# A change to a kernel

A Trainium2 kernel in Tile for eight cores. Each change is traced through the code before it is run; then its result is given, and at the end why.

## The inputs

From the reference program:

~~~python
D_MODEL = 1024
BATCH = 1
SEQ = 1024
DEPTH = 2
N_META = 16
NORM_EPS = 1e-6
SSM_D_INNER = 2 * D_MODEL
SSM_HEAD_DIM = 64
SSM_HEADS = SSM_D_INNER // SSM_HEAD_DIM
SSM_GROUPS = 4
SSM_HEADS_PER_GROUP = SSM_HEADS // SSM_GROUPS
SSM_STATE = 128
SSM_CONV = 4
SSM_CHUNK = 256
SSM_CONV_DIM = SSM_D_INNER + 2 * SSM_GROUPS * SSM_STATE
SSM_IN_DIM = SSM_D_INNER + SSM_CONV_DIM + SSM_HEADS
SB_HEAD_DIM = 64
SB_HEADS = D_MODEL // SB_HEAD_DIM
SB_WIDTH = SB_HEADS * SB_HEAD_DIM
SB_Q_BLOCK = 128
D_FF = 256 * ((8 * D_MODEL // 3 + 255) // 256)
FFN_CONV = 3
kernel_name = 'hybrid_ssd_stickbreaking_yoco'
_drawn_inputs = setup_float32
def setup_float32(seed: int = 0) -> dict:
    key = jax.random.key(0)
    ks = jax.random.split(key, 32)
    n_a = DEPTH // 2
    n_b = DEPTH - n_a
    f32 = jnp.float32
    def nrm(k, shape, scale):
        return jax.random.normal(k, shape, f32) * scale
    def gain(k, shape):
        return 1.0 + 0.02 * jax.random.normal(k, shape, f32)
    dt0 = jnp.exp(jax.random.uniform(ks[6], (n_a, SSM_HEADS), f32, np.log(1e-3), np.log(1e-1)))
    dt_bias = dt0 + jnp.log(-jnp.expm1(-dt0))
    return {
        'x': jax.random.normal(ks[0], (BATCH, SEQ, D_MODEL), f32),
        'meta_tokens': nrm(ks[1], (N_META, D_MODEL), 1.0),
        'ssd_norm': gain(ks[2], (n_a, D_MODEL)),
        'ssd_w_in': nrm(ks[3], (n_a, D_MODEL, SSM_IN_DIM), D_MODEL ** -0.5),
        'ssd_conv_w': nrm(ks[4], (n_a, SSM_CONV, SSM_CONV_DIM), SSM_CONV ** -0.5),
        'ssd_conv_b': nrm(ks[5], (n_a, SSM_CONV_DIM), 0.02),
        'ssd_dt_bias': dt_bias,
        'ssd_a_log': jnp.log(jax.random.uniform(ks[7], (n_a, SSM_HEADS), f32, 1.0, 16.0)),
        'ssd_d_skip': jax.random.uniform(ks[8], (n_a, SSM_HEADS), f32, 0.5, 1.5),
        'ssd_gate_norm': gain(ks[9], (n_a, SSM_D_INNER)),
        'ssd_w_out': nrm(ks[10], (n_a, SSM_D_INNER, D_MODEL), SSM_D_INNER ** -0.5),
        'kv_norm': gain(ks[11], (D_MODEL,)),
        'w_kv': nrm(ks[12], (D_MODEL, 2 * SB_WIDTH), D_MODEL ** -0.5),
        'sb_norm': gain(ks[13], (n_b, D_MODEL)),
        'sb_w_q': nrm(ks[14], (n_b, D_MODEL, SB_WIDTH), D_MODEL ** -0.5),
        'sb_w_o': nrm(ks[15], (n_b, SB_WIDTH, D_MODEL), SB_WIDTH ** -0.5),
        'ffn_norm': gain(ks[16], (DEPTH, D_MODEL)),
        'ffn_w_up': nrm(ks[17], (DEPTH, D_MODEL, 2 * D_FF), D_MODEL ** -0.5),
        'ffn_conv_w': nrm(ks[18], (DEPTH, FFN_CONV, 2 * D_FF), FFN_CONV ** -0.5),
        'ffn_conv_b': nrm(ks[19], (DEPTH, 2 * D_FF), 0.02),
        'ffn_w_down': nrm(ks[20], (DEPTH, D_FF, D_MODEL), D_FF ** -0.5),
        'final_norm': gain(ks[21], (D_MODEL,)),
    }
def setup_float32(seed=0):
    import zlib
    import numpy as np
    out = dict(_drawn_inputs(seed))
    spreads = {}
    factors = {'ssd_gate_norm': 3.409,
     'kv_norm': 6.223,
     'sb_norm': 8.0,
     'ffn_norm': 3.678,
     'ffn_conv_b': 3.706,
     'final_norm': 2.754}
    for name, (base, spread) in spreads.items():
        noise = np.random.default_rng([zlib.crc32(name.encode()), seed]).standard_normal(out[name].shape)
        drawn = base * np.exp(spread * noise) if base else spread * noise
        out[name] = jnp.asarray(drawn.astype(out[name].dtype))
    for name, factor in factors.items():
        out[name] = (out[name] * factor).astype(out[name].dtype)
    return out
def setup_inputs():
    return {k: jnp.asarray(v).astype(jnp.bfloat16) for k, v in setup_float32(0).items()}
~~~

## The kernel

This version passes the check below. Parts that the changes do not touch are left out, as marked.

~~~python
import concourse.bass as bass
from concourse import mybir
BF = mybir.dt.bfloat16
HF = mybir.dt.float16
F32 = mybir.dt.float32
I32 = mybir.dt.int32
A = mybir.AluOpType
F = mybir.ActivationFunctionType
AX = mybir.AxisListType
G8 = [list(range(8))]
ALL = ("core_a", "core_b", "hbm")
T = 1040
EPS = 1e-6
PIECES = [(0, 272), (272, 256), (528, 256), (784, 128), (912, 128)]
NP = len(PIECES)
LP = NP - 1
CH = [(0, 16)] + [(16 + 128 * i, 128) for i in range(8)]
# ... lines 18 to 33 left out
class Drv:
    LAT = 0.15
# ... lines 36 to 42 stand in the diff
    def add(self, gen, w=0.0, t=None):
        if t is None:
            t = self.cur.t if self.cur else 0.0
        self.tasks.append(Task(gen, w, t))
# ... lines 47 to 53 left out
        self.cur = k
# ... lines 55 to 60 left out
    def run(self):
        fresh = list(self.tasks)
# ... lines 63 to 65 left out
        while self.tasks:
            best = None
            again = False
            for k in sorted(self.tasks, key=lambda k: k.w):
# ... lines 70 to 94 left out
                e, c, tab = r[0], r[1], r[2]
# ... lines 96 to 110 left out
            e, c, tab, nd, tok = k.req
# ... lines 112 to 120 left out
def op(e, c, tab=None, nd=False, tok=None):
    return (e, c, tab, nd, tok)
def acq(n, m=1):
    return ("acq", n, m)
def kernel(tc, ins, outs):
    nc = tc.nc
    out = outs[0]
    V, S, P, TE = nc.vector, nc.scalar, nc.gpsimd, nc.tensor
    from contextlib import ExitStack
    with ExitStack() as es:
        wp = es.enter_context(tc.sbuf_pool(name="wp", bufs=1, side="left"))
        kp = es.enter_context(tc.sbuf_pool(name="kp", bufs=2, side="left"))
        sp1c = tc.sbuf_pool(name="sp1", bufs=2, side="left")
        sp2c = tc.sbuf_pool(name="sp2", bufs=2, side="right")
        pools = {"sp1": sp1c.__enter__(), "sp2": sp2c.__enter__()}
        sp = pools["sp1"]
        pp = es.enter_context(tc.psum_pool(name="pp", bufs=1))
        def ps_mm():
            return pp.tile([128, 512], F32, name="ps_mm", tag="mm", bufs=3)
        def ps_aux():
# ... lines 141 to 147 stand in the diff
        for t in prms:
            V.memset(t[:], 0.0)
        rows = {}
        nrow = [0, 0, 0]
        def prow(key, src, n, w=128, ti=2, eng=None):
            r0 = nrow[ti]
            (eng or nc.sync).dma_start(out=prms[ti][r0:r0 + n, 0:w], in_=src)
            rows[key] = (ti, r0)
            nrow[ti] += n
        cw, cb = ins["ssd_conv_w"][0], ins["ssd_conv_b"]
        wi = ins["ssd_w_in"][0].rearrange("(k p) n -> p k n", p=128)
        win = sp.tile([128, 8, 772], BF, name="win", bufs=1)
        uT = sp.tile([128, 8, T], HF, name="uT", bufs=1)
        xbig = [wp.tile([128, 6528], HF, name="xbig", tag="big", bufs=4)[:, 0:5120].bitcast(BF).rearrange("p (c f) -> p c f", c=5) for _ in range(2)]
        xall = [xbig[c // 5][:, c % 5, :] for c in range(9)]
        def ldx(c0):
            nc.sync.dma_start(out=xbig[c0 // 5][:, c0 % 5:c0 % 5 + 2, :], in_=x[0, 128 * (c0 - 1):128 * (c0 + 1), :].rearrange("(c p) f -> p c f", p=128))
# ... lines 165 to 191 stand in the diff
        for t, nm in ((dtb, "ssd_dt_bias"), (alog, "ssd_a_log"), (dsk, "ssd_d_skip")):
            nc.sync.dma_start(out=t[:], in_=ins[nm][:, bass.ds(pid_sp * 4, 4)].to_broadcast([128, 4]))
        ldw(0, 256, pid_sp * 256)
# ... lines 195 to 207 stand in the diff
            prow("gq", ins["sb_norm"][0].rearrange("(k p) -> k p", p=128), 8)
            assert nrow[2] <= 128
        wout = wp.tile([128, 16, 128], BF, name="wout")
        def after(dst, src):
            V.tensor_copy(dst, src)
        wup, wdn = [], []
        def load_wout():
# ... lines 215 to 239 stand in the diff
        tri = wp.tile([128, 128], F32, name="tri")
        P.affine_select(out=tri[:], in_=idf[:], compare_op=A.is_ge, fill=0.0, base=0, pattern=[[1, 128]], channel_multiplier=-1)
        P.affine_select(out=idf[:], in_=tri[:], compare_op=A.is_ge, fill=0.0, base=0, pattern=[[-1, 128]], channel_multiplier=1)
        idb = wp.tile([128, 128], BF, name="idb")
        V.tensor_copy(idb[:], idf[:])
        idh = wp.tile([128, 128], HF, name="idh")
# ... lines 246 to 257 left out
        V.tensor_add(sel[:], sel[:], idf[:, 72:108])
        prmT = [wp.tile([128, 128], F32, name=f"prmT{i}") for i in range(3)]
        def prm_ready(i, n):
            ptb = ps_aux()[:].bitcast(BF)
            TE.transpose(ptb[:, 0:128], prms[i][:], idb[:])
            V.tensor_copy(prmT[i][:, 0:n], ptb[:, 0:n])
# ... lines 264 to 270 stand in the diff
        def prm_task(i, n):
            yield op("PE", 0.1, tok=("aux", 1))
            ptb = ps_aux()[:].bitcast(BF)
            TE.transpose(ptb[:, 0:128], prms[i][:], idb[:])
            yield op("DVE", 0.1)
            V.tensor_copy(prmT[i][:, 0:n], ptb[:, 0:n])
            D.rel("aux")
            D.fire(evp[i])
        class Stage:
# ... lines 280 to 282 left out
            def enter(self, dsts):
                assert len(dsts) == self.n
                self.cm = tc.collective(replica_groups=G8, shared_outs=dsts, sems=max(len(dsts), 44 if self is stg[0] else 0), stream=self.stream)
# ... lines 286 to 289 left out
            def send(self, dst, src, pat, us, ev):
                sem = self.cc.sems[self.i]
                self.i += 1
                n = self.cc.remote_dma_broadcast_einops(dst, src, remote_sem=sem, repeat=pat)
# ... lines 294 to 299 left out
        def ssbuf(name, fs):
            return [wp.tile([128, 8 * f], F32, name=f"{name}{p}")[:].rearrange("p (r f) -> p r f", r=8) for p, f in enumerate(fs)]
# ... lines 302 to 320 left out
            v = halves(lambda: wp.tile([128, 2176], HF, name=name, tag="ua", bufs=6), 2176, 1)
            return [v(p).rearrange("p (r f) -> p r f", r=8) for p in range(NP)]
        stg = [Stage(14, "a"), Stage(8, "b"), Stage(13, "a"), Stage(9, "b"), Stage(9, "a"), Stage(12, "b")]
        B = {}
# ... lines 325 to 364 left out
        def sumsq(sq_tiles, chunks, t0, eps, out):
# ... lines 366 to 368 left out
            for i, c in enumerate(chunks):
                q0, q = CH[c]
# ... lines 371 to 379 left out
            D.rel("aux")
        def rbroadcast(rcols, chunks):
            ps = ps_aux()
# ... lines 383 to 389 stand in the diff
        ev_u = [Ev() for _ in range(9)]
        ev_hT, ev_ld, ev_ldu = Ev(), {0: Ev(), 1: Ev()}, {0: Ev(), 1: Ev()}
        ev_win = {g: Ev() for g in "abcdz"}
# ... lines 393 to 415 stand in the diff
            for k in range(8):
                TE.transpose(pst[:, k, 0:q], xn[0:q, k * 128:(k + 1) * 128], idh[0:q, 0:q])
            D.rel("xn")
            if c % 3 == 2:
                yield op("ACT", 0.95)
                S.copy(uT[:, :, q0:q0 + q], pst[:, :, 0:q])
            else:
                yield op("DVE", 0.62)
                V.tensor_copy(uT[:, :, q0:q0 + q], pst[:, :, 0:q])
            D.rel("aux")
            D.fire(ev_u[c])
        def win_task(g):
# ... lines 428 to 436 stand in the diff
        def hT_task():
            yield ev_u[8]
            yield op("PE", 0.1, tok=("aux", 1))
            psx = ps_aux()[:].bitcast(BF)
            TE.transpose(psx[:, 0:16], xo[0:16, 0, :], idb[0:16, 0:16])
# ... lines 442 to 452 left out
        sp2 = pools["sp2"]
# ... lines 454 to 466 left out
        are = wp.tile([128, 36], F32, name="are")
        arow = wp.tile([128, 128], BF, name="arow")
        ev_dt, ev_arow = Ev(), Ev()
        def dt_task():
            yield ev_win["d"]
            for c in range(9):
                q0, q = CH[c]
                yield ev_u[c]
                yield op("PE", 0.25, None, True, ("aux", 1) if c == 0 else None)
                if c == 0:
                    psd = ps_aux()
# ... lines 478 to 488 stand in the diff
            S.activation(dte[:], dtx[:], F.Abs)
# ... lines 490 to 512 stand in the diff
            S.activation(dend[:], dend[:], F.Exp)
            D.fire(ev_dt)
# ... lines 515 to 521 stand in the diff
        ev_raw = [[Ev() for _ in range(4)] for _ in range(NP)]
        ev_xc = [[Ev() for _ in range(4)] for _ in range(NP)]
        ev_z = [Ev(2) for _ in range(NP)]
        ev_in = Ev(6 * NP)
        def silu_half(dst, ps, n, half, bias=None):
            yield acq("th")
            yield op("ACT", 0.06 + n * 0.00083, "exp")
            th = sp2.tile([128, 272], HF, name="th", tag="th", bufs=3)
            if bias is None:
                S.activation(th[:, 0:n], ps[:, 0:n], F.Tanh)
                yield op("DVE", 0.05 + n * 0.00118)
# ... lines 533 to 539 stand in the diff
            D.rel("th")
        def in_task(p, j):
            t0, n = PIECES[p]
# ... lines 543 to 575 left out
        def cd_task():
            yield evp[1]
            yield op("DVE", 0.1)
            for i in range(4):
                V.tensor_scalar(cbh[:, i:i + 1], pc(f"cb{i}"), 0.5, None, A.mult)
            for i in range(4):
                for k in range(4):
                    yield op("DVE", 0.14)
                    V.tensor_scalar(cdg[:, i, k, :], idb[:], pc(f"cw{i}", k), None, A.mult)
                D.fire(ev_cd[i])
# ... lines 586 to 594 left out
        def chunk_a(c):
            q0, q = CH[c]
            p = piece_of[c]
            tok = slice(q0, q0 + q)
            yield ev_dt
            for i in range(3):
# ... lines 601 to 607 stand in the diff
                TE.transpose(ptx[0:q, j * 128:(j + 1) * 128], xc[j][:, tok], idh[:])
            TE.transpose(ptx[0:q, 256:384], xc[2][:, tok], idh[:])
            yield op("DVE", 0.34)
            xdt = sp2.tile([128, 4, 64], HF, name="xdt", tag="xdt", bufs=3)
            V.tensor_tensor(xdt[0:q], ptx[0:q, 0:256].rearrange("p (e f) -> p e f", e=4), dt[0:q, c, :].unsqueeze(2).to_broadcast([q, 4, 64]), A.mult)
# ... lines 613 to 641 left out
        def chunk_b(c):
            q0, q = CH[c]
            p = piece_of[c]
            tok = slice(q0, q0 + q)
            yield ev_arow
            yield ev_xc[p][2]
            yield ev_xc[p][3]
# ... lines 649 to 655 stand in the diff
            for e in range(4):
                ce = c * 4 + e
                TE.matmul(bc[:, e, 0:q], sel[0:108, ce:ce + 1].to_broadcast([108, 128]), arow[0:108, 0:q], start=(e == 0), stop=True, skip_group_check=True)
            TE.matmul(bank[0:q, 0:q], xc[2][:, tok], xc[3][:, tok], start=True, stop=True)
# ... lines 660 to 676 left out
            D.rel("aux")
            yield op("DVE", 0.35)
            Gm = sp2.tile([128, 4, 128], HF, name="Gm", tag="Gm", bufs=3)
            V.tensor_tensor(Gm[0:q, :, 0:q], M[0:q, :, 0:q], cbm[0:q, 0:q].unsqueeze(1).to_broadcast([q, 4, q]), A.mult)
            yield ev_x[c]
# ... lines 682 to 688 stand in the diff
                TE.matmul(o, xdts[c][0:q, e, :], Gm[0:q, e, 0:q], start=True, stop=(c == 0))
                if c > 0:
                    TE.matmul(o, Sh[c - 1][:, e * 64:(e + 1) * 64], Ce[:, e, 0:q], start=False, stop=True)
# ... lines 692 to 706 left out
        def gate(p):
            t0, n = PIECES[p]
            chs = PCH[p]
            nch = len(chs)
# ... lines 711 to 713 left out
            sq = sp2.tile([128, 2, 272], HF, name="sqy", tag="sqy")
            yield op("ACT", 0.55)
            S.activation(sq[:, :, 0:n], yz[:, :, t0:t0 + n], F.Square, scale=512.0 ** -0.5)
            ss = kp.tile([128, nch], F32, name="ssg", tag=f"ssg{nch}")
# ... lines 718 to 721 left out
            stg[0 if p < 4 else 1].send(sg, ss[:], "R p f -> S p R f", 0.05, e)
            yield e
            yield evp[2]
            yield op("DVE", 0.1)
# ... lines 726 to 734 stand in the diff
            for j in range(2):
                V.scalar_tensor_tensor(hg[:, j, :], yz[:, j, t0:t0 + n], pc(f"gate{j}"), pr[:, 0:n], A.mult, A.mult)
            D.rel("aux")
            yield op("POOL", 0.1)
            te = stg[0 if p < 4 else 1].send(B["ya"][p], hg, "R p j f -> S p R j f", us_of(2.9, n), ev_g[p])
# ... lines 740 to 742 left out
        def send_h(p, gain, k, ssn, un, ev):
            t0, n = PIECES[p]
            chs = PCH[p]
            nch = len(chs)
            yield acq("sq")
            sq = kp.tile([128, 272], HF, name="sqh", tag="sqh", bufs=3)
            yield op("ACT", 0.31)
            S.activation(sq[:, 0:n], hT[:, t0:t0 + n], F.Square, scale=1.0 / 32)
            ss = kp.tile([128, nch], F32, name="ssh", tag=f"ssh{nch}", bufs=3)
# ... lines 752 to 756 left out
            stg[k].send(sg, ss[:], "R p f -> S p R f", 0.05, e)
            yield e
            yield op("DVE", 0.1)
# ... lines 760 to 768 stand in the diff
            if gain is None:
                V.tensor_tensor(uo[:, 0:n], hT[:, t0:t0 + n], pr[:, 0:n], A.mult)
            else:
                V.scalar_tensor_tensor(uo[:, 0:n], hT[:, t0:t0 + n], gain, pr[:, 0:n], A.mult, A.mult)
            D.rel("aux")
# ... lines 774 to 776 left out
        def w_out(p):
            t0, n = PIECES[p]
# ... lines 779 to 802 left out
        def pool2():
# ... lines 804 to 814 left out
            def parts():
# ... lines 816 to 828 left out
            for k in range(8):
                yield op("DVE", 0.3)
                V.tensor_scalar(wq16[:, k, 0, :], wq[:, k, 0, :], pc("gq", k), None, A.mult)
                V.tensor_scalar(wq16[:, k, 1:3, :], wq[:, k, 1:3, :], pc("gkv", k), None, A.mult)
            D.fire(ev_wq)
        ev_up = [[[Ev() for _ in range(6)] for _ in range(NP)] for _ in range(2)]
        ev_upd = [[Ev(6) for _ in range(NP)] for _ in range(2)]
# ... lines 836 to 848 stand in the diff
            cwk = lambda k: pc(f"fw{jj}", (l * 3 + k) * 2 + h, 1, w_)
# ... lines 850 to 856 stand in the diff
                yield ev_up[l][p - 1][j]
            yield op("DVE", 0.1 + n * 0.0012)
            V.scalar_tensor_tensor(t[0:w_, 0:n], upb[j][0:w_, 1 + t0:1 + t0 + n], cwk(1), t[0:w_, 0:n], A.mult, A.add)
            yield op("DVE", 0.1 + n * 0.0012)
            o = ap1.tile([128, 272], HF, name="fco", tag="fco", bufs=6)
            V.scalar_tensor_tensor(o[0:w_, 0:n], upb[j][0:w_, t0:t0 + n], cwk(0), t[0:w_, 0:n], A.mult, A.add)
            hold[h] = o
# ... lines 864 to 870 stand in the diff
            yield evp[2]
            yield acq("fp")
            hold = {}
            e = Ev(2)
# ... lines 875 to 895 stand in the diff
            D.fire(ev)
        def ffn(l, p):
            t0, n = PIECES[p]
# ... lines 899 to 906 left out
            yield op("POOL", 0.1)
            te = stg[k].send(B[f"ha{l}"][p], hidbox[0], "R p j f -> S p R j f", us_of(4.4, n), ev_ha[l][p])
            D.rel("hid", te)
# ... lines 910 to 923 stand in the diff
            if l == 0:
                yield from send_h(p, None, 2, "sg3", "hs", ev_us["q"][p])
            else:
                yield from final(p)
# ... lines 928 to 930 left out
        def qk_task(p, m):
            t0, n = PIECES[p]
            yield ev_us["q"][p]
            yield ev_wq
            ua = B["hs"][p]
# ... lines 936 to 949 left out
        def v_task(c):
            q0, q = CH[c]
            p = piece_of[c]
            t0, n = PIECES[p]
            yield ev_us["q"][p]
            yield ev_wq
            ua = B["hs"][p]
# ... lines 957 to 964 left out
        def at_unit(c, hd, po, ev):
            q0, q = CH[c]
            p = piece_of[c]
            L = q0 + q
# ... lines 969 to 972 left out
            parts = [(CH[nb][0], L, list(range(nb, c + 1)))] + ([(0, CH[nb][0], list(range(nb)))] if nb else [])
# ... lines 974 to 994 left out
            wt = ap2.tile([128, T], HF, name="wt", tag="wt")
            subs = []
            for i, (lo, hi, bs) in enumerate(parts):
# ... lines 998 to 1007 left out
                fp = max(D.eng["POOL"], t2) + 0.1 + 0.002 * n
# ... lines 1009 to 1011 left out
                g.tensor_tensor(wt[0:q, lo:hi], keep[0:q, lo + 1:hi + 1], keep[0:q, lo:hi], A.subtract)
                subs.append(D.cur.t)
            D.rel("kp")
            yield acq("wT")
            wT = ap2.tile([128, 9, 128], HF, name="wT", tag="wT")
# ... lines 1017 to 1023 stand in the diff
                    TE.transpose(ptw[0:kn, b - bs[0], 0:q], wt[0:q, k0:k0 + kn], idh[0:q, 0:q])
                yield op("ACT", (0.2 if bs[0] == 0 else 0.05) + len(bs) * 0.107)
                if bs[0] == 0:
                    S.copy(wT[0:16, 0, 0:q], ptw[0:16, 0, 0:q])
                    if len(bs) > 1:
                        S.copy(wT[:, 1:len(bs), 0:q], ptw[:, 1:len(bs), 0:q])
                else:
                    S.copy(wT[:, bs[0]:bs[0] + len(bs), 0:q], ptw[:, 0:len(bs), 0:q])
# ... lines 1032 to 1038 stand in the diff
                TE.matmul(po[hp, 0:q], vt[0:kn, b, hp], wT[0:kn, b, 0:q], start=(i == 0), stop=(i == c))
            D.rel("wT")
# ... lines 1041 to 1043 left out
        def at_chunk(c):
            q0, q = CH[c]
            p = piece_of[c]
            t0, n = PIECES[p]
# ... lines 1048 to 1064 left out
            po = ps_aux()
# ... lines 1066 to 1076 left out
        def w_o(p):
            t0, n = PIECES[p]
# ... lines 1079 to 1092 left out
        def final(p):
# ... lines 1094 to 1099 left out
            fh = kp.tile([128, 256], HF, name="fh", tag="fh")
            V.tensor_scalar(fh[:, 0:m], hT[:, f0:f0 + m], pc("gfin"), None, A.mult)
            sq = kp.tile([128, 272], HF, name="sqh", tag="sqh", bufs=3)
            yield op("ACT", 0.09 + m * 0.00085)
            S.activation(sq[:, 0:m], hT[:, f0:f0 + m], F.Square, scale=1.0 / 32)
            ss = kp.tile([128, nf], F32, name="ssh", tag=f"ssh{nf}", bufs=3)
# ... lines 1106 to 1130 left out
            fo = pools["ap2"].tile([128, T + 1], F32, name="fo", tag="keep", bufs=4)[:, 0:1024].bitcast(BF).rearrange("p (a f) -> p a f", a=2)
            o0 = f0 - 16
            for i in range(nf):
                fsrc = B["fa"][p][:, i].rearrange("p r f -> p (r f)")
                if nf == 2 and i == 0:
                    yield op("ACT", 0.95, None, True)
                    S.activation(fo[:, i, :], fsrc, F.Copy, scale=r[:, i:i + 1])
                else:
                    yield op("DVE", 0.5)
                    V.tensor_scalar(fo[:, i, :], fsrc, r[:, i:i + 1], None, A.mult)
# ... lines 1141 to 1150 stand in the diff
            for dst in parts:
                yield op("DVE", 0.07)
                V.tensor_copy(dst, onesf[0:1, 0:1])
                D.dma = max(D.dma, D.cur.t + 1.0) + us
                D.cur.t += gap
        def late():
            yield ev_u[8]
            late_params()
# ... lines 1159 to 1183 stand in the diff
        D.add(prm_task(2, 128), 2.0, 30.0)
        D.add(stages(), 0.0)
        for p in range(NP):
            for i, j in enumerate((2, 3, 4, 5, 0, 1)):
# ... lines 1188 to 1208 left out
~~~

## The check

Each version is built for the chip and then run in the instruction-level simulator with its race detector on. The run must end, and the outputs must be finite and agree with the reference within bounds. A version can fail by a data race, a semaphore race, a deadlock, NaN or inf, wrong values, a read of memory that it has not written, or a refusal by the build. The simulator fills memory that was never written with NaN and refuses most reads of bytes that still belong to an earlier tile. Tile gives a tile its slot at its first write; tiles of one tag take their slots in the order in which the code first writes them, while other ready work may be reordered; a deadlock over slots is found when the kernel is built.

## Change 1, to the kernel above

~~~diff
--- before.py
+++ after.py
@@ -36,7 +36,7 @@
     def __init__(self, tokens):
         self.eng = {"PE": 0.0, "ACT": 0.0, "DVE": 0.0, "POOL": 0.0}
         self.dma = 0.0
-        self.tab = None
+        self.tab = "exp"
         self.tasks = []
         self.tok = {k: [0.0] * n for k, n in tokens.items()}
         self.cur = None
@@ -141,7 +141,6 @@
             return pp.tile([128, 512], F32, name="ps_aux", tag="aux", bufs=5)
         pid_sp = nc.sync.partition_id()
         pid_v = nc.vector.partition_id()
-        pid_act = nc.scalar.partition_id()
         es.enter_context(tc.manual_schedule(engines={mybir.EngineType.PE, mybir.EngineType.Activation, mybir.EngineType.DVE, mybir.EngineType.Pool}))
         x = ins["x"]
         prms = [wp.tile([128, 128], BF, name=f"prm{i}") for i in range(3)]
@@ -165,27 +164,34 @@
         SPE = nc.sync
         def ldw(lo, hi, src):
             SPE.dma_start(out=win[:, :, lo:hi], in_=wi[:, :, bass.ds(src, hi - lo)])
-        for j in range(2):
-            prow(f"cw{j}", cw[:, bass.ds(pid_act * 256 + j * 128, 128)], 4, ti=1, eng=S)
-        prow("cw2", cw[:, bass.ds((pid_act // 2) * 128 + 2048, 128)], 4, ti=1, eng=S)
-        prow("cw3", cw[:, bass.ds((pid_act // 2) * 128 + 2560, 128)], 4, ti=1, eng=S)
-        prow("cb", cb[0, bass.ds(pid_act * 256, 256)].rearrange("(j n) -> j n", j=2), 2, ti=1, eng=S)
-        prow("cb2", cb[:, bass.ds((pid_act // 2) * 128 + 2048, 128)], 1, ti=1, eng=S)
-        prow("cb3", cb[:, bass.ds((pid_act // 2) * 128 + 2560, 128)], 1, ti=1, eng=S)
         SPE.dma_start(out=xall[0][0:16, :], in_=ins["meta_tokens"][:, :])
         ldx(1)
         prow("gin", ins["ssd_norm"][0].rearrange("(k p) -> k p", p=128), 8, ti=0)
         ldw(256, 512, pid_sp * 256 + 2048)
         ldx(3)
+        g_sp = pid_sp // 2
+        def prow2(keys, src, n):
+            r0 = nrow[1]
+            if n == 1:
+                nc.sync.dma_start(out=prms[1][r0:r0 + 2, :], in_=src[:, 0, :])
+            else:
+                for j in range(2):
+                    nc.sync.dma_start(out=prms[1][r0 + n * j:r0 + n * j + n, :], in_=src[j])
+            for j in range(2):
+                rows[keys[j]] = (1, r0 + n * j)
+            nrow[1] += 2 * n
+        prow2(("cw0", "cw1"), cw[:, bass.ds(pid_sp * 256, 256)].rearrange("k (j n) -> j k n", j=2), 4)
+        prow2(("cw2", "cw3"), cw[:, 2048:3072].rearrange("k (j m) -> j k m", j=2)[:, :, bass.ds(g_sp * 128, 128)], 4)
+        prow2(("cb0", "cb1"), cb[:, bass.ds(pid_sp * 256, 256)].rearrange("k (j n) -> j k n", j=2), 1)
+        prow2(("cb2", "cb3"), cb[:, 2048:3072].rearrange("k (j m) -> j k m", j=2)[:, :, bass.ds(g_sp * 128, 128)], 1)
         ldw(512, 640, (pid_sp // 2) * 128 + 4096)
         ldw(640, 768, (pid_sp // 2) * 128 + 4608)
         ldx(5)
         ldw(768, 772, pid_sp * 4 + 5120)
         ldx(7)
         prow("gate", ins["ssd_gate_norm"][0, bass.ds(pid_sp * 256, 256)].rearrange("(j n) -> j n", j=2), 2, ti=2)
-        for nm in ("cb", "gate"):
-            ti, r0 = rows[nm]
-            rows[nm + "0"], rows[nm + "1"] = (ti, r0), (ti, r0 + 1)
+        ti, r0 = rows["gate"]
+        rows["gate0"], rows["gate1"] = (ti, r0), (ti, r0 + 1)
         dtb = wp.tile([128, 4], BF, name="dtb")
         alog = wp.tile([128, 4], BF, name="alog")
         dsk = wp.tile([128, 4], BF, name="dsk")
@@ -195,13 +201,14 @@
         xo = sp.tile([128, 9, 128], BF, name="xo", bufs=1)
         nc.sync.dma_start(out=xo[:, 1:9, :], in_=x[0][:, bass.ds(pid_sp * 128, 128)].rearrange("(c p) n -> p c n", p=128))
         nc.sync.dma_start(out=xo[0:16, 0, :], in_=ins["meta_tokens"][:, bass.ds(pid_sp * 128, 128)])
+        f0_sp = nc.s_assert_within(pid_sp * 384 - ((pid_sp + 1) // 8) * 256, 0, 2432, skip_runtime_bounds_check_because="the core index is 0 to 7")
+        BLK = [(R, j) for R in range(8) for j in range(1 if R == 6 else 3)]
         def late_params():
             fw = ins["ffn_conv_w"].rearrange("l k (h c) -> (l k h) c", h=2)
             fb = ins["ffn_conv_b"].rearrange("l (h c) -> (l h) c", h=2)
             for j in range(3):
-                w = 128 if j < 2 else 96
-                prow(f"fw{j}", fw[:, bass.ds(pid_sp * 352 + j * 128, w)], 12, w)
-                prow(f"fb{j}", fb[:, bass.ds(pid_sp * 352 + j * 128, w)], 4, w)
+                prow(f"fw{j}", fw[:, bass.ds(f0_sp + j * 128, 128)], 12)
+                prow(f"fb{j}", fb[:, bass.ds(f0_sp + j * 128, 128)], 4)
             prow("gffn", ins["ffn_norm"][:, :], 2)
             prow("gfin", ins["final_norm"].rearrange("(a n) -> a n", a=1), 1)
             prow("gkv", ins["kv_norm"].rearrange("(k p) -> k p", p=128), 8)
@@ -215,25 +222,23 @@
             yield wout[0:1, 0, 0:1]
             nc.sync.dma_start(out=wout[:], in_=ins["ssd_w_out"][0].rearrange("(k p) n -> p k n", p=128))
         def load_up(l, parts):
-            wu = wp.tile([128, 8, 704], BF, name=f"wup{l}", tag="wup", bufs=1)
+            wu = wp.tile([128, 8, 768], BF, name=f"wup{l}", tag="wup", bufs=1)
             wup.append(wu)
             us = ins["ffn_w_up"][l].rearrange("(k p) n -> p k n", p=128)
             m = 8 // parts
             for i in range(parts):
                 for h in range(2):
-                    yield wu[0:1, i * m, 352 * h:352 * h + 1]
-                    nc.sync.dma_start(out=wu[:, i * m:i * m + m, 352 * h:352 * h + 352], in_=us[:, i * m:i * m + m, bass.ds(pid_sp * 352 + 2816 * h, 352)])
+                    yield wu[0:1, i * m, 384 * h:384 * h + 1]
+                    nc.sync.dma_start(out=wu[:, i * m:i * m + m, 384 * h:384 * h + 384], in_=us[:, i * m:i * m + m, bass.ds(f0_sp + 2816 * h, 384)])
         def load_down(l, parts):
-            wd = wp.tile([128, 8, 3, 128], BF, name=f"wdn{l}", tag="wdn", bufs=1)
+            wd = wp.tile([128, 22, 128], BF, name=f"wdn{l}", tag="wdn", bufs=1)
             wdn.append(wd)
-            dsrc = ins["ffn_w_down"][l].rearrange("(r f) n -> f r n", r=8)
-            m = 8 // parts
-            for j in range(3):
-                w = 128 if j < 2 else 96
-                for i in range(parts):
-                    yield wd[0:1, i * m, j, 0:1]
-                    nc.sync.dma_start(out=wd[0:w, i * m:i * m + m, j, :], in_=dsrc[j * 128:j * 128 + w, i * m:i * m + m])
-        warmb = sp.tile([128, 512], BF, name="warmb", bufs=1)
+            dsrc = ins["ffn_w_down"][l].rearrange("(b f) n -> f b n", f=128)
+            cuts = [22 * i // parts for i in range(parts + 1)]
+            for lo, hi in zip(cuts, cuts[1:]):
+                yield wd[0:1, lo, 0:1]
+                nc.sync.dma_start(out=wd[:, lo:hi, :], in_=dsrc[:, lo:hi, :])
+        warmb = wp.tile([128, 512], BF, name="warmb", bufs=1)
         V.memset(warmb[:], 0.0)
         idf = wp.tile([128, 128], F32, name="idf")
         V.memset(idf[:], 1.0)
@@ -264,7 +269,7 @@
         def pc(key, off=0, n=1, w=128):
             ti, r0 = rows[key]
             return prmT[ti][0:w, r0 + off:r0 + off + n]
-        D = Drv({"mm": 3, "aux": 5, "xn": 2, "cv": 2, "th": 3, "ca": 2, "cb": 3, "hg": 2, "sq": 3, "uo": 2, "fp": 3, "hid": 2, "kp": 4, "wt": 2, "wT": 2, "po": 2, "ot": 2, "fo": 2, "fh": 2})
+        D = Drv({"mm": 3, "aux": 5, "xn": 4, "cv": 6, "th": 3, "ca": 2, "cb": 3, "hg": 2, "sq": 3, "uo": 2, "fp": 3, "hid": 2, "kp": 4, "wt": 2, "wT": 2, "po": 2, "ot": 2, "fo": 2, "fh": 2})
         evp = [Ev() for _ in range(3)]
         def mmc(n, k=1):
             return k * (n * 0.00052 + 0.002)
@@ -383,7 +388,7 @@
             t0 = CH[chunks[0]][0]
             for i, c in enumerate(chunks):
                 q0, q = CH[c]
-                TE.matmul(ps[:, q0 - t0:q0 - t0 + q], rcols[0:q, i:i + 1].to_broadcast([q, 128]), idf[0:q, 0:q], start=True, stop=True)
+                TE.matmul(ps[:, q0 - t0:q0 - t0 + q], rcols[0:q, i:i + 1].to_broadcast([q, 128]), idh[0:q, 0:q], start=True, stop=True)
             return ps
         hT = wp.tile([128, T], F32, name="hT")
         win16 = win[:].bitcast(HF)
@@ -393,23 +398,17 @@
         def x_task(c):
             q0, q = CH[c]
             yield acq("xn")
-            junk = sp.tile([128, 1024], HF, name="junk", tag="junk", bufs=2)
-            ss = kp.tile([128, 1], F32, name="ss0", tag="ss0")
-            if c == 0:
-                yield op("DVE", 1.86)
-                V.tensor_tensor(junk[0:q, :], xall[c][0:q, :], xall[c][0:q, :], A.mult)
-                V.tensor_reduce(ss[0:q, :], junk[0:q, :], AX.X, A.add)
-            else:
-                yield op("ACT", 1.04)
-                S.activation(junk[0:q, :], xall[c][0:q, :], F.Square, accum_out=ss[0:q, :])
+            xn = sp.tile([128, 1024], HF, name="xn", tag="xn", bufs=4)
+            ss = kp.tile([128, 1], F32, name="ss0", tag="ss0", bufs=4)
+            yield op("ACT", 1.04)
+            S.activation(xn[0:q, :], xall[c][0:q, :], F.Square, accum_out=ss[0:q, :])
             yield op("POOL", 0.15)
-            xs = kp.tile([128, 1], F32, name="rs_x", tag="rs_x")
+            xs = kp.tile([128, 1], F32, name="rs_x", tag="rs_x", bufs=4)
             P.tensor_scalar(xs[0:q, :], ss[0:q, :], 1.0 / 1024, EPS, A.mult, A.add)
             yield op("POOL", 0.5)
-            r0 = kp.tile([128, 1], F32, name="r0", tag="r0")
+            r0 = kp.tile([128, 1], F32, name="r0", tag="r0", bufs=4)
             P.tensor_tensor(r0[0:q, :], xs[0:q, :], mhalf[0:q, 0:1], A.pow)
             yield op("DVE", 0.45)
-            xn = sp.tile([128, 1024], HF, name="xn", tag="xn")
             V.tensor_scalar(xn[0:q, :], xall[c][0:q, :], r0[0:q, :], None, A.mult)
             yield op("PE", 0.55, tok=("aux", 1))
             pst = ps_aux()[:].bitcast(HF).rearrange("p (k t) -> p k t", k=8)
@@ -428,9 +427,9 @@
             yield evp[0]
             lo, hi = {"a": (256, 512), "b": (512, 640), "c": (640, 768), "d": (768, 772), "z": (0, 256)}[g]
             for k in range(8):
-                yield op("DVE", 0.06 + (hi - lo) * 0.00055)
+                yield op("POOL", 0.6) if g == "z" else op("DVE", 0.06 + (hi - lo) * 0.00055)
                 if g == "z":
-                    V.tensor_scalar(win16[:, k, lo:hi], win[:, k, lo:hi], pc("gin", k), 0.5, A.mult, A.mult)
+                    P.tensor_scalar(win16[:, k, lo:hi], win[:, k, lo:hi], pc("gin", k), 0.5, A.mult, A.mult)
                 else:
                     V.tensor_scalar(win16[:, k, lo:hi], win[:, k, lo:hi], pc("gin", k), None, A.mult)
             D.fire(ev_win[g])
@@ -478,11 +477,14 @@
                     psd3 = psd[:, 0:36].rearrange("p (c e) -> p c e", e=4)
                 for k in range(8):
                     TE.matmul(psd3[0:q, c, :], uT[:, k, q0:q0 + q], win16[:, k, 768:772], start=(k == 0), stop=(k == 7))
-            yield op("DVE", 0.2)
             dv = dsk[:].rearrange("p (j e) -> p j e", e=2)
+            yield op("DVE", 0.1)
             V.tensor_copy(dcol[0:64, :], dv[0:64, :, 0])
+            yield op("DVE", 0.1)
             V.tensor_copy(dcol[64:128, :], dv[64:128, :, 1])
+            yield op("DVE", 0.1)
             V.tensor_tensor(dtx[:, 1:9, :], psd3[:, 1:9, :], dtb[:].unsqueeze(1).to_broadcast([128, 8, 4]), A.add)
+            yield op("DVE", 0.1)
             V.tensor_tensor(dtx[0:16, 0, :], psd3[0:16, 0, :], dtb[0:16, :], A.add)
             yield op("ACT", 0.5, "exp")
             S.activation(aneg[:], alog[:], F.Exp)
@@ -490,23 +492,32 @@
             S.activation(dte[:], dte[:], F.Exp, scale=-1.0)
             yield op("ACT", 0.15, "ln")
             S.activation(dte[:], dte[:], F.Ln, bias=1.0)
-            yield op("DVE", 0.4)
+            yield op("DVE", 0.1)
             V.tensor_scalar(aneg[:], aneg[:], -1.0, None, A.mult)
+            yield op("DVE", 0.1)
             V.scalar_tensor_tensor(dt[:, 1:9, :], dtx[:, 1:9, :], 0.0, dte[:, 1:9, :], A.max, A.add)
+            yield op("DVE", 0.1)
             V.scalar_tensor_tensor(dt[0:16, 0, :], dtx[0:16, 0, :], 0.0, dte[0:16, 0, :], A.max, A.add)
+            yield op("DVE", 0.1)
             V.tensor_tensor(dta[:], dt[:], aneg[:].unsqueeze(1).to_broadcast([128, 9, 4]), A.mult)
             yield op("PE", 0.3)
             psa = psd[:, 128:256]
             TE.matmul(psa[:, 0:36], tri[:], dta[:].rearrange("p c e -> p (c e)"), start=True, stop=True)
             TE.matmul(psa[:, 36:72], onesf[:], dta[:].rearrange("p c e -> p (c e)"), start=True, stop=True)
-            yield op("DVE", 0.7)
             acf = acs[:].rearrange("p c e -> p (c e)")
+            yield op("DVE", 0.1)
             V.tensor_copy(acf, psa[:, 0:36])
+            yield op("DVE", 0.1)
             V.tensor_tensor(dend[:].rearrange("p c e -> p (c e)"), psa[:, 36:72], acf, A.subtract)
+            yield op("DVE", 0.1)
             V.tensor_scalar(nacs[:].rearrange("p c e -> p (c e)"), acf, -1.0, None, A.mult)
+            yield op("DVE", 0.1)
             V.tensor_copy(asp[:, 0:36], acf)
+            yield op("DVE", 0.1)
             V.tensor_tensor(are[:], acf, asp[:, 0:36], A.subtract)
+            yield op("DVE", 0.1)
             V.tensor_copy(asp[:, 36:72], are[:])
+            yield op("DVE", 0.1)
             V.tensor_tensor(asp[:, 72:108], are[:], asp[:, 36:72], A.subtract)
             yield op("ACT", 0.2, "exp")
             S.activation(cd[:].rearrange("p c e -> p (c e)"), psa[:, 36:72], F.Exp)
@@ -515,7 +526,7 @@
             yield op("PE", 0.1)
             psr = psd[:, 256:512].bitcast(BF)
             TE.transpose(psr[0:108, 0:128], asp[:], idb[:])
-            yield op("DVE", 0.15)
+            yield op("DVE", 0.1)
             V.tensor_copy(arow[0:108, :], psr[0:108, 0:128])
             D.rel("aux")
             D.fire(ev_arow)
@@ -533,7 +544,7 @@
                 V.scalar_tensor_tensor(dst, th[:, 0:n], 1.0, ps[:, 0:n], A.add, A.mult)
             else:
                 S.activation(th[:, 0:n], ps[:, 0:n], F.Tanh, bias=half, scale=0.5)
-                yield op("DVE", 0.18 + n * 0.00128)
+                yield op("DVE", 0.33 + n * 0.00128)
                 V.tensor_scalar(th[:, 0:n], th[:, 0:n], 0.5, 0.5, A.mult, A.add)
                 V.scalar_tensor_tensor(dst, ps[:, 0:n], bias, th[:, 0:n], A.add, A.mult)
             D.rel("mm")
@@ -601,7 +612,7 @@
                 yield ev_xc[p][i]
             if c >= 3:
                 yield ev_bd[c - 3]
-            yield op("PE", 0.2, tok=("aux", 1))
+            yield op("PE", 0.33, tok=("aux", 1))
             bank = ps_aux()
             ptx = bank[:, 0:192].bitcast(HF)
             for j in range(2):
@@ -649,7 +660,7 @@
             if c > 0:
                 yield ev_bb[c - 1]
             yield acq("cb")
-            yield op("PE", 0.5, tok=("aux", 2))
+            yield op("PE", 0.34, tok=("aux", 2))
             D.fire(ev_bb[c])
             bct, bank = ps_aux(), ps_aux()
             bc = bct[:].rearrange("p (e l) -> p e l", e=4)
@@ -682,7 +693,7 @@
             if c > 0:
                 yield ev_a[c - 1]
                 D.cur.t = max(D.cur.t, D.eng["POOL"] + 0.15)
-            yield op("PE", 0.55)
+            yield op("PE", 0.37)
             py = bank[:, 256:512].rearrange("p (j l) -> p j l", j=2)
             for e in range(4):
                 o = py[64 * (e % 2):64 * (e % 2) + 64, e // 2, 0:q]
@@ -726,9 +737,9 @@
             stt = kp.tile([128, 1, nch], F32, name="stt", tag=f"stt{nch}")
             V.tensor_tensor(stt[:], sg[:, bass.ds((pid_v // 2) * 2, 1), :], sg[:, bass.ds((pid_v // 2) * 2 + 1, 1), :], A.add)
             yield op("POOL", 0.7)
-            r = kp.tile([128, nch], F32, name="rg", tag=f"rg{nch}")
+            r = kp.tile([128, nch], HF, name="rg", tag=f"rg{nch}")
             P.tensor_tensor(r[:], stt[:, 0, :], mhalf[:, 0:nch], A.pow)
-            yield op("PE", 0.5, tok=("aux", 1))
+            yield op("PE", 0.06 + n * 0.0005, tok=("aux", 1))
             pr = rbroadcast(r, chs)
             yield op("DVE", 0.8)
             hg = sp2.tile([128, 544], HF, name="hg", tag="hg")[:, 0:2 * n].rearrange("p (j f) -> p j f", j=2)
@@ -760,9 +771,9 @@
             st = kp.tile([128, nch], F32, name="sth", tag=f"sth{nch}", bufs=3)
             V.tensor_reduce(st[:], sg.rearrange("p r c -> p c r"), AX.X, A.add)
             yield op("POOL", 0.75)
-            r = kp.tile([128, nch], F32, name="rh", tag=f"rh{nch}", bufs=3)
+            r = kp.tile([128, nch], HF, name="rh", tag=f"rh{nch}", bufs=3)
             P.tensor_tensor(r[:], st[:], mhalf[:, 0:nch], A.pow)
-            yield op("PE", 0.5, tok=("aux", 1))
+            yield op("PE", 0.06 + n * 0.0005, tok=("aux", 1))
             pr = rbroadcast(r, chs)
             yield op("DVE", 0.41)
             uo = kp.tile([128, 272], HF, name="uo", tag="uo", bufs=3)
@@ -836,13 +847,13 @@
         ev_ha = [[Ev() for _ in range(NP)] for _ in range(2)]
         def up_half(l, p, jj, h, hold, ev):
             t0, n = PIECES[p]
-            w_ = 128 if jj < 2 else 96
+            w_ = 128
             j = h * 3 + jj
             ua = B[f"us{l}"][p]
             yield op("PE", mmc(n, 8), tok=("mm", 1))
             ps = ps_mm()
             for k in range(8):
-                TE.matmul(ps[0:w_, 0:n], wup[l][:, k, h * 352 + jj * 128:h * 352 + jj * 128 + w_], ua[:, k, :], start=(k == 0), stop=(k == 7))
+                TE.matmul(ps[0:w_, 0:n], wup[l][:, k, h * 384 + jj * 128:h * 384 + jj * 128 + 128], ua[:, k, :], start=(k == 0), stop=(k == 7))
             D.fire(ev_upd[l][p])
             ap1 = pools["ap1"]
             t = ap1.tile([128, 272], F32, name="fcv", tag="fcv", bufs=6)
@@ -850,7 +861,7 @@
             yield op("ACT", 0.05 + n * 0.00083)
             S.copy(upb[j][0:w_, 2 + t0:2 + t0 + n], ps[0:w_, 0:n])
             D.fire(ev_up[l][p][j])
-            yield op("ACT", 0.1 + n * 0.00135)
+            yield op("ACT", 0.23 + n * 0.00085)
             S.activation(t[0:w_, 0:n], ps[0:w_, 0:n], F.Identity, bias=pc(f"fb{jj}", l * 2 + h, 1, w_), scale=cwk(2))
             D.rel("mm")
             if p > 0:
@@ -864,7 +875,7 @@
             D.fire(ev)
         def up_pair(l, p, jj, hidbox, ev):
             t0, n = PIECES[p]
-            w_ = 128 if jj < 2 else 96
+            w_ = 128
             yield ev_us[l][p]
             yield ev_ap1
             yield ev_ldu[l]
@@ -875,21 +886,17 @@
             for h in range(2):
                 D.add(up_half(l, p, jj, h, hold, e), D.cur.w)
             yield e
-            fresh = False
             if not hidbox:
                 yield acq("hid")
                 if not hidbox:
                     hidbox.append(pools["ap1"].tile([128, 816], HF, name="hid", tag="hid", bufs=2)[:, 0:3 * n].rearrange("p (j f) -> p j f", j=3))
-                    fresh = True
                 else:
                     D.rel("hid")
             hid = hidbox[0]
             yield op("ACT", 0.05 + n * 0.00095, "sig")
             sg = pools["ap1"].tile([128, 272], HF, name="fsg", tag="fsg", bufs=3)
             S.activation(sg[0:w_, 0:n], hold[0][0:w_, 0:n], F.Sigmoid)
-            yield op("DVE", 0.05 + n * 0.0019, None)
-            if fresh:
-                V.memset(hid[96:128, 2, :], 0.0)
+            yield op("DVE", 0.35 + n * 0.0007, None)
             V.tensor_tensor(sg[0:w_, 0:n], sg[0:w_, 0:n], hold[0][0:w_, 0:n], A.mult)
             V.tensor_tensor(hid[0:w_, jj, :], sg[0:w_, 0:n], hold[1][0:w_, 0:n], A.mult)
             D.rel("fp")
@@ -910,14 +917,12 @@
             yield ev_ha[l][p]
             yield ev_ld[l]
             ha = B[f"ha{l}"][p]
-            for R in range(8):
-                if R % 2 == 0:
-                    yield op("PE", mmc(n, 6), None, R < 6, ("mm", 1) if R == 0 else None)
-                    if R == 0:
+            for i, (R, j) in enumerate(BLK):
+                if i % 6 == 0:
+                    yield op("PE", mmc(n, 6 if i < 18 else 4), None, i < 18, ("mm", 1) if i == 0 else None)
+                    if i == 0:
                         ps = ps_mm()
-                for j in range(3):
-                    w_ = 128 if j < 2 else 96
-                    TE.matmul(ps[:, 0:n], wdn[l][0:w_, R, j, :], ha[0:w_, R, j, :], start=(R == 0 and j == 0), stop=(R == 7 and j == 2))
+                TE.matmul(ps[:, 0:n], wdn[l][:, i, :], ha[:, R, j, :], start=(i == 0), stop=(i == 21))
             yield op("DVE", 0.34)
             V.tensor_tensor(hT[:, t0:t0 + n], hT[:, t0:t0 + n], ps[:, 0:n], A.add)
             D.rel("mm")
@@ -1017,7 +1022,7 @@
             t3 = D.cur.t
             for (lo, hi, bs), ts_ in zip(parts, subs):
                 D.cur.t = max(ts_, t3) if hi != L else ts_
-                yield op("PE", 0.05 + 0.085 * len(bs), tok=("aux", 1))
+                yield op("PE", 0.04 + 0.11 * len(bs), tok=("aux", 1))
                 ptw = ps_aux()[:].bitcast(HF).rearrange("p (b t) -> p b t", b=8)
                 for b in bs:
                     k0, kn = CH[b]
@@ -1032,7 +1037,7 @@
                 D.rel("aux")
                 t3 = D.cur.t
             D.rel("wt")
-            yield op("PE", 0.05 + 0.085 * (c + 1))
+            yield op("PE", 0.04 + 0.11 * (c + 1))
             order = [b for _, _, bs in parts for b in bs]
             for i, b in enumerate(order):
                 k0, kn = CH[b]
@@ -1141,10 +1146,12 @@
                 nc.sync.dma_start(out=out[0, o0 + 128 * i:o0 + 128 * i + 128, :], in_=fo[:, i, :])
             D.rel("fo")
         def warm():
-            for i in range(2):
-                yield op("PE", 1.7, None, False, ("aux", 1))
+            for i in range(13):
+                if i == 3:
+                    D.cur.w = 10.0
+                yield op("PE", 1.6 if i < 3 else 0.43, None, False, ("aux", 1))
                 ps = ps_aux()
-                for k in range(4):
+                for k in range(4 if i < 3 else 2):
                     TE.matmul(ps[:], warmb[:, 0:128], warmb[:], start=True, stop=True)
                 D.rel("aux")
         def paced(parts, gap, us):
@@ -1159,25 +1166,25 @@
             yield from paced(load_wout(), 2.0, 1.5)
             yield from paced(load_up(0, 1), 2.0, 2.2)
             D.fire(ev_ldu[0])
-            yield from paced(load_down(0, 1), 2.0, 1.5)
+            yield from paced(load_down(0, 3), 2.0, 1.5)
             D.fire(ev_ld[0])
         def late1():
             yield ev_us["q"][LP]
             yield from paced(load_up(1, 4), 1.2, 0.6)
             D.fire(ev_ldu[1])
-            yield from paced(load_down(1, 2), 1.5, 0.75)
+            yield from paced(load_down(1, 6), 1.5, 0.75)
             D.fire(ev_ld[1])
         W_ = lambda stage, p: 0.3 * stage + 0.4 * p
         D.add(warm(), -20.0, 0.7)
         D.add(prm_task(0, 8), -1.0, 4.2)
-        D.add(prm_task(1, 24), -1.0, 4.5)
+        D.add(prm_task(1, 24), -1.0, 7.6)
         tx = [2.3, 4.15, 4.15, 7.55, 7.55, 11.9, 11.9, 13.9, 13.9]
         for c in range(9):
-            D.add(x_task(c), 0.05 * c, tx[c])
-        for g, t in (("a", 6.0), ("b", 9.0), ("c", 10.4), ("d", 12.6), ("z", 15.4)):
-            D.add(win_task(g), 0.5, t)
+            D.add(x_task(c), 0.1 * c, tx[c])
+        for g, t, w in (("a", 6.0, 0.15), ("b", 9.0, 0.3), ("c", 10.4, 0.35), ("d", 12.6, 0.5), ("z", 15.4, 2.0)):
+            D.add(win_task(g), w, t)
         D.add(hT_task(), 1.0)
-        D.add(cd_task(), 0.3, 4.5)
+        D.add(cd_task(), 0.25, 7.6)
         D.add(dt_task(), -20.0)
         D.add(late(), 1.0)
         D.add(late1(), 0.0)
~~~

### Trace

1. The diff in order.
- `Drv.tab` starts as `"exp"`.
- `pid_act` and the ACT-queue parameter loads go; `prow2` fills `prms[1]` on sync instead.
- FFN features are cut at `f0_sp` in three blocks of 128, with `BLK` and new shapes for `wup` and `wdn`.
- `warmb` moves from `sp` to `wp`.
- Tokens `xn` go 2→4 and `cv` 2→6.
- `rbroadcast` uses `idh`, and `rg`/`rh` become HF.
- `x_task` squares into `xn`; `junk` goes.
- `win_task("z")` moves to Pool.
- `dt_task` gains yields.
- `hid` loses its memset.
- `warm` runs 13 trips.
- Load splits, weights, start times and op costs change.

2. `self.tab = "exp"`: the printed uses pass table names only as a scheduling argument of `op`. The activations still name their functions. The Trainium skill's ScalarE page says the compiler back end puts a load before every activation that needs one. The lines of `Drv` that use `tab` are left out; nothing printed makes the field alter data.

3. Does `prow2` put the rows where `pc` reads them? `cw` is [4, 3072]. For `cw0/cw1`, the 256 columns at `pid*256` become [2, 4, 128]; `src[0]` goes to rows 0–3 and `src[1]` to 4–7. For `cw2/cw3`, columns 2048:3072 split into j=2, m=512; the slice at `g*128` gives 2048+128g and 2560+128g, the old addresses, in rows 8–11 and 12–15. `cb` is [1, 3072]; `src[:, 0, :]` is [2, 128], rows 16–17, then 18–19. The total is 20 rows, and `prm_task(1, 24)` copies 24 columns of a tile zeroed by `V.memset(t[:], 0.0)`. The keys `cw0..3` and `cb0..3` are those read by `cd_task`; `gate0/1` are set from `rows["gate"]`. The loads are emitted before any task, so the later transpose depends on them.

4. Are the feature ranges right? D_FF is 2816 = 22·128. For pid 0, f0=0; for pid 3, 1152; for pid 6, 2304−0; for pid 7, 2688−256 = 2432. Core 7 covers 2432..2815 and core 6 covers 2304..2687, an overlap of two blocks. The up load ends at 2432+2816+384 = 5632, the exact width. `fw` ends at 2432+256+128 = 2816. All fit.

5. Is any block counted twice in the down product? `BLK` gives R=0..5 three blocks each (i=0..17), R=6 one (i=18), R=7 three (i=19..21). Index i must be feature block i: R=5, j=2 gives 17; R=6, j=0 is 2304/128 = 18; R=7, j=0 is 2432/128 = 19; the last is 2688/128 = 21. `dsrc` as `"(b f) n -> f b n"` has b=22, so `wdn[:, i, :]` agrees. Core 6's duplicate j=1,2 arrive but are not read. `start` is at 0, `stop` at 21; the yields fall at 0, 6, 12, 18 with 6, 6, 6, 4 matmuls. The accumulation is one group in one `mm` bank, n at most 272 fp32, within 2 KiB.

6. Does dropping the memset of `hid[96:128, 2, :]` leave bytes unwritten? With `w_ = 128`, `hid[0:w_, jj, :]` covers all 128 partitions for jj=0,1,2, and the parameter rows are loaded 128 wide. `wup` is written in full: each h half is 384 columns, and the reads end at 384+256+128 = 768. The allocation of `upb` is left out; its printed accesses now name all 128 partitions.

7. The down cuts for 3 parts are 0, 7, 14, 22; for 6 parts 0, 3, 7, 11, 14, 18, 22. No part is empty and the union is 22. Each marker `wd[0:1, lo, 0:1]` lies inside the DMA that follows it, so the DMA is a tracked overwrite. `ev_ld` fires only after the last part is emitted.

8. `x_task`: ACT writes `xn` and an F32 accumulator, Pool forms r0, DVE rewrites `xn`, and PE transposes it. Could the square survive into the transpose? The DVE `tensor_scalar` is emitted between and covers the same `[0:q, :]`, so the overwrite and the following read are tracked dependencies. At c=0 only 16 rows are written and 16 read. Four tokens meet four slots; `ss0`, `rs_x` and `r0` also rise to four, so a fifth first write is emitted after a `D.rel("xn")`. Slots and tokens match.

9. `rbroadcast` now multiplies HF by HF with `idh`, already used by `x_task`. Both printed callers make an HF `r`. Each product has one nonzero term, so the only new error is one fp16 rounding of a scale, about 2^-11. Pool writes SBUF, not PSUM. In `final`, lines making `r` are left out and untouched, and the printed part uses it as a per-token scale.

10. `win_task("z")`: `yield op("POOL", 0.6) if ... else ...` yields one of two ops. Pool reads `win`, writes `win16` at the same bytes with equal element size, and takes `pc("gin", k)` from SBUF. No PSUM operand appears, and each Q7 core stays on its own partitions, so the cross-core hazard of the Trainium skill's GPSIMD page does not arise. `ev_win["z"]` fires after the eighth trip.

11. `dt_task`: its yields let other DVE work in between, while `psd` is held by its aux token until after `arow`. The order within `asp` stays: 0:36, `are`, 36:72, 72:108. All writes precede the transpose.

12. `warm`: could late trips touch a closed pool? `warmb` is now in `wp`, open for the whole kernel. Every trip takes one aux token, makes one tile, writes it and releases the token, holding nothing while waiting. Five tokens match five `aux` bufs.

13. The `cv` token count rises to 6, but its acquisition and any tile of that name are in left-out `in_task` lines. Were the slots fewer than six, issue order on an engine could meet a slot wait; the printed lines cannot decide it.

14. Does `prm_task(2, 128)` still follow `late_params`? It starts at simulated time 30.0, and `late` waits on `ev_u[8]`, whose task starts at 13.9 with weight 0.8. Several microseconds of work fit inside that margin, though the selection code is left out.

15. Space: `wup` +1024, `wdn` −512, `warmb` +1024 in `wp`; `sp` loses 1024, as `junk` −4096 balances `xn` +4096. Net growth of `wp` is about 1.5 KiB, and the total cannot be formed.

16. The indices, shapes, markers and dependencies close. The riskiest printed access is `wdn[l][:, i, :]` against `ha[:, R, j, :]`, closed by `for j in range(1 if R == 6 else 3)`. What remains is the unseen `cv` use and the SBUF total. The forecast is a pass.

Verdict before the run: it passes the check (chance of passing: 80 in 100).

### Result

The version passed the check.

## Why change 1 passed

A near version deadlocked:

~~~text
concourse.bass_interp.DeadlockException: Deadlock detected!
Tile ps_mm_1775 (needed by I-1776, InstMatmult from kernel.py::793) is waiting for a slot of tag 'mm' of pool 'pp' (bufs=3); all of that tag's slots are held by ps_mm_1694, ps_mm_1739, ps_mm_1763.
If the tiles on a line above must be live at the same time, raise bufs= for their tag or give some of them another tag.
Core 0, ins I-1703, BassTilePoolBoundary (release boundary of pool sp1) from kernel.py::804 deadlocked waiting for instruction I-1958, InstMatmult from kernel.py::1158 to complete in instruction I-1703
[cut]
~~~

From that version to this one (the hunks that bear on the fault; 17 others are left out):

~~~diff
--- before.py
+++ after.py
@@ -224,17 +229,15 @@
             for i in range(parts):
                 for h in range(2):
-                    yield wu[0:1, i * m, 352 * h:352 * h + 1]
-                    nc.sync.dma_start(out=wu[:, i * m:i * m + m, 352 * h:352 * h + 352], in_=us[:, i * m:i * m + m, bass.ds(pid_sp * 352 + 2816 * h, 352)])
+                    yield wu[0:1, i * m, 384 * h:384 * h + 1]
+                    nc.sync.dma_start(out=wu[:, i * m:i * m + m, 384 * h:384 * h + 384], in_=us[:, i * m:i * m + m, bass.ds(f0_sp + 2816 * h, 384)])
         def load_down(l, parts):
-            wd = wp.tile([128, 8, 3, 128], BF, name=f"wdn{l}", tag="wdn", bufs=1)
+            wd = wp.tile([128, 22, 128], BF, name=f"wdn{l}", tag="wdn", bufs=1)
             wdn.append(wd)
-            dsrc = ins["ffn_w_down"][l].rearrange("(r f) n -> f r n", r=8)
-            m = 8 // parts
-            for j in range(3):
-                w = 128 if j < 2 else 96
-                for i in range(parts):
-                    yield wd[0:1, i * m, j, 0:1]
-                    nc.sync.dma_start(out=wd[0:w, i * m:i * m + m, j, :], in_=dsrc[j * 128:j * 128 + w, i * m:i * m + m])
-        warmb = sp.tile([128, 512], BF, name="warmb", bufs=1)
+            dsrc = ins["ffn_w_down"][l].rearrange("(b f) n -> f b n", f=128)
+            cuts = [22 * i // parts for i in range(parts + 1)]
+            for lo, hi in zip(cuts, cuts[1:]):
+                yield wd[0:1, lo, 0:1]
+                nc.sync.dma_start(out=wd[:, lo:hi, :], in_=dsrc[:, lo:hi, :])
+        warmb = wp.tile([128, 512], BF, name="warmb", bufs=1)
         V.memset(warmb[:], 0.0)
         idf = wp.tile([128, 128], F32, name="idf")
@@ -1150,5 +1147,5 @@
             D.rel("fo")
         def warm():
-            for i in range(18):
+            for i in range(13):
                 if i == 3:
                     D.cur.w = 10.0
~~~

Most breakable was the clock-warming matmul stream. `warm()` now makes 13 trips; from trip 3 `D.cur.w = 10.0` lets the scheduler put them late, and each reads `warmb`. What keeps this right is `warmb = wp.tile(...)`: `wp` stays open for the whole kernel, so no trip belongs to a pool that closes midway.

The near version still had `warmb = sp.tile(...)`, with 18 trips. Its message names the `BassTilePoolBoundary` of `sp1`, I-1703, waiting for I-1958, an `InstMatmult` from `kernel.py::1158`. The last hunk puts `D.rel("fo")` at line 1150 of that version, so line 1158 is the `TE.matmul` of `warm()`, which reads `warmb` from `sp`; its number, past the boundary's, suggests a late trip. I-1776 waits for an `mm` slot, all three held. Likely I-1958 stands behind I-1776 on PE, and the holders' release needs work behind the boundary, closing the cycle; the message is cut there. The rule, from the message: a pool's release waits for the last access to its tiles.

The kernel before the change also had `warmb` in `sp`, but only two trips, at weight -20.0, so likely before the boundary. No run is shown of 13 trips with `sp`, or of 18 with `wp`. As the check states, a deadlock over slots is found when the kernel is built.

On a chip. No chip run of this version is shown, and a pass in the simulator leaves that open.

The trace in hindsight. Step 12 decided it: it asked whether late trips touch a closed pool and closed that with `warmb` in `wp`. It did not say that the cost of the old place would be a cycle through the release boundary and the `mm` slots, and step 16 ranked the `wdn` index as riskiest instead.

Recounted: 20 rows in step 3, 22 blocks in step 5, the cuts in step 7, and 1024 - 512 + 1024 = 1536 bytes in step 15 all hold.

Steps 2, 6, 13 and 15 rested on left-out lines; step 14's margin was a guess. The pass settles, for the simulator, the `cv` tokens, the 128-row `upb` accesses, the order of `prm_task(2, 128)` and the space.

To carry over. When filler matmuls are added or made low priority, check which pool holds their operand: if it closes midway, its release waits for the last of them, and work queued ahead on PE may itself need what lies behind that release.
